# A change to a kernel

A Trainium2 kernel in Tile. Each change is traced through the code before it is run; then its result is given, and at the end why.

## The inputs

From the reference program:

~~~python
D_MODEL = 1024
BATCH = 1
SEQ = 256
DEPTH = 2
HEAD_DIM = 64
A_HEADS = 4
A_CONFIGS = ((128, 1), (512, 4), (2048, 16))
B_HEADS = 4
B_KV_HEADS = 2
B_WINDOW = 128
ROPE_THETA = 150000.0
C_HEADS = 8
C_KV_HEADS = 2
CMP_BLOCK = 32
CMP_STRIDE = 16
CMP_HIDDEN = 256
SEL_BLOCK = 64
SEL_TOPK = 16
C_WINDOW = 512
BLOCK = 128
REL_BUCKETS = 32
REL_MAX_DIST = 2048
D_FF = 4 * D_MODEL
MIX_WIDTH = (A_HEADS + B_HEADS + C_HEADS) * HEAD_DIM
DN_ALPHA = (2 * DEPTH) ** 0.25
DN_BETA = (8 * DEPTH) ** -0.25
LN_EPS = 1e-5
NEG = -1e30
FORCE = 1e4
IN_WIDTHS = (
    A_HEADS * HEAD_DIM, A_HEADS * HEAD_DIM, A_HEADS * HEAD_DIM,
    B_HEADS * HEAD_DIM, B_KV_HEADS * HEAD_DIM, B_KV_HEADS * HEAD_DIM,
    C_HEADS * HEAD_DIM,
    C_KV_HEADS * HEAD_DIM, C_KV_HEADS * HEAD_DIM,
    C_KV_HEADS * HEAD_DIM, C_KV_HEADS * HEAD_DIM,
    C_KV_HEADS * HEAD_DIM, C_KV_HEADS * HEAD_DIM,
    C_HEADS * 3,
)
N_IN = sum(IN_WIDTHS)
_drawn_inputs = setup_inputs
def setup_inputs(seed: int = 0) -> dict:
    key = jax.random.key(seed)
    ks = jax.random.split(key, 16)
    f32 = jnp.float32
    nrm = lambda k, shape, s: jax.random.normal(k, shape, f32) * s
    return {
        "x": nrm(ks[0], (BATCH, SEQ, D_MODEL), 1.0),
        "c": nrm(ks[1], (BATCH, D_MODEL), 1.0),
        "positions": jnp.broadcast_to(jnp.arange(SEQ, dtype=jnp.int32), (BATCH, SEQ)),
        "w_in": nrm(ks[2], (DEPTH, D_MODEL, N_IN), D_MODEL ** -0.5),
        "w_out": nrm(ks[3], (DEPTH, MIX_WIDTH, D_MODEL), DN_BETA * MIX_WIDTH ** -0.5),
        "rel_bias": nrm(ks[4], (REL_BUCKETS, A_HEADS + C_HEADS), 0.2),
        "sinks": nrm(ks[5], (DEPTH, B_HEADS), 1.0),
        "cmp_pos": nrm(ks[6], (DEPTH, 2, CMP_BLOCK, HEAD_DIM), 0.1),
        "cmp_w1": nrm(ks[7], (DEPTH, 2, CMP_BLOCK * HEAD_DIM, CMP_HIDDEN), (CMP_BLOCK * HEAD_DIM) ** -0.5),
        "cmp_w2": nrm(ks[8], (DEPTH, 2, CMP_HIDDEN, HEAD_DIM), CMP_HIDDEN ** -0.5),
        "mlp_w1": nrm(ks[9], (DEPTH, D_MODEL, D_FF), D_MODEL ** -0.5),
        "mlp_w2": nrm(ks[10], (DEPTH, D_FF, D_MODEL), DN_BETA * D_FF ** -0.5),
        "ada_w": nrm(ks[11], (DEPTH, D_MODEL, 6 * D_MODEL), 0.1 * D_MODEL ** -0.5),
        "ada_b": nrm(ks[12], (DEPTH, 6 * D_MODEL), 0.01),
        "ln_g": 1.0 + nrm(ks[13], (DEPTH, 2, D_MODEL), 0.02),
        "ln_b": nrm(ks[14], (DEPTH, 2, D_MODEL), 0.02),
    }
def setup_inputs(seed=0):
    import zlib
    import numpy as np
    out = dict(_drawn_inputs(seed))
    spreads = {}
    factors = {'rel_bias': 4.184, 'sinks': 8.0, 'cmp_pos': 5.082, 'ada_b': 4.644}
    for name, (base, spread) in spreads.items():
        noise = np.random.default_rng([zlib.crc32(name.encode()), seed]).standard_normal(out[name].shape)
        drawn = base * np.exp(spread * noise) if base else spread * noise
        out[name] = __import__('jax').numpy.asarray(drawn.astype(out[name].dtype))
    for name, factor in factors.items():
        out[name] = (out[name] * factor).astype(out[name].dtype)
    return out
~~~

## The kernel

This version passes the check below. Parts that the changes do not touch are left out, as marked.

~~~python
import math
from contextlib import ExitStack
import numpy as np
import concourse.bass as bass
import concourse.tile as tile
from concourse import mybir
from concourse._compat import with_exitstack
F32 = mybir.dt.float32
F32R = mybir.dt.float32r
I32 = mybir.dt.int32
AF = mybir.ActivationFunctionType
OP = mybir.AluOpType
AX = mybir.AxisListType
PSUM = bass.MemoryType.PSUM
DRAM = bass.MemoryType.DRAM
S, D, DEPTH, FF, N_IN = 256, 1024, 2, 4096, 2584
KC = D // 128
NCMP = 15
BIG = 1e30
LN_EPS = 1e-5
RT2 = math.sqrt(2.0)
GELU_C = math.sqrt(2.0 / math.pi)
NTOE = 384
SPARES = (('w', 'P', 'qk'), ('w', 'qk', 'P', 'mx'))
EARLY = 3
FO = (1, 3)
WARM = 8
TURN = 6
ORDER = ('kv0..21s4.3sa5.s.Acb.6.B7C..Ee', '.ts..q0412...ss3s.kva5cb.67AB.E..Ce')
GV = ('v', 'h', 'v', 'v', 'v')
START = ('', 'r', 'e', '', '', '', '', '', 'cbbpb')
GROUPS = ((0, 4, 0), (4, 8, 32))
_c = lambda o, n=64: list(range(o, o + n))
T_TILES = (
    [_c(1792, 128), _c(1920, 128), _c(2048, 128), _c(2304, 128)]
    + [_c(1280 + 64 * g) + _c(1280 + 64 * (g + 4)) for g in range(4)]
    + [_c(768 + 64 * t) + _c(768 + 64 * (t + 2)) for t in range(2)]
    + [_c(1024, 128), _c(0, 128), _c(128, 128), _c(256, 128), _c(384, 128)]
)
VC_COLS = _c(2176, 128) + _c(2432, 128) + _c(2560, 24)
VAB_COLS = _c(512, 256) + _c(1152, 128)
NVC, NVAB = len(VC_COLS), len(VAB_COLS)
_FIRST = [c for t in T_TILES[:10] for c in t] + VC_COLS
NFIRST = len(_FIRST)
_LATE = [("t10", 0, 8, T_TILES[10]), ("vab0", 0, 4, VAB_COLS), ("vab1", 4, 4, VAB_COLS),
         ("t11", 0, 8, T_TILES[11] + T_TILES[12]), ("t13", 0, 8, T_TILES[13] + T_TILES[14])]
CHUNKS = [[(f"k{k}", k, 1, _FIRST) for k in range(KC)] + _LATE,
          [("vc0", 0, 6, VC_COLS), ("vc1", 6, 2, VC_COLS)]
          + [(f"t{t}", 0, 8, T_TILES[t] + T_TILES[t + 1]) for t in (0, 2, 4, 6, 8)] + _LATE]
CHUNK_OFF = [{}, {}]
# ... lines 51 to 55 left out
W_IN_SIZE = _o
MIX_ROWS = ([r for g in range(4) for r in _c(512 + 64 * g) + _c(512 + 64 * (g + 4))]
            + [r for t in range(2) for r in _c(256 + 64 * t) + _c(256 + 64 * (t + 2))]
            + _c(0, 256))
ADA = {1: (1024, 1536, 0, 512), 2: (4096, 4608, 3072, 3584)}
GATE = {3: 2048, 4: 5120}
def _consts():
    i = np.arange(128)
    ident = np.eye(128, dtype=np.float32)
    swap64 = np.zeros((128, 128), np.float32)
    swap64[(i + 64) % 128, i] = 1.0
# ... lines 67 to 75 left out
    freq = (np.float32(150000.0) ** (-np.arange(half, dtype=np.float32) / half)).astype(np.float32)
    frq = freq[i % 32][:, None]
    sgn = np.where(i % 64 < 32, -1.0, 1.0).astype(np.float32)[:, None]
    mhalf = np.full((128, 1), -0.5, np.float32)
    sel = (i[:, None] % 32 == np.arange(32)[None, :]).astype(np.float32)
    vmask = (i[:, None] // 16 == np.arange(8)[None, :]).astype(np.float32)
    return np.concatenate([swap64, swap32, maskb, cmask, cval, frq, sgn, mhalf, sel, vmask, ident[::-1]], axis=1)
def _onehot():
    d = (NTOE - 1 - 127) - np.arange(NTOE) + 0
    d = 255 - np.arange(NTOE)
    dd = np.maximum(d, 1).astype(np.float32)
    large = 16 + (np.log(dd / 16) / math.log(2048 / 16) * 16).astype(np.int32)
    b = np.where(d < 16, np.maximum(d, 0), np.minimum(large, 31))
    out = np.zeros((33, 2, NTOE), np.float32)
# ... lines 90 to 97 left out
CO = dict(swap64=0, swap32=128, maskb=256, cmask=512, cval=544, frq=576, sgn=577, mhalf=578, sel=579, vmask=611, flip=619)
NCO = 747
P1 = dict(c=0, ab0=8, sel2=24, ident=26)
NP1 = 154
P2 = dict(ab=0, ln=48, pos=96, w2=160, sink=672)
NP2 = 680
@with_exitstack
def trunk_kernel(ctx: ExitStack, tc: tile.TileContext, a):
    nc = tc.nc
    pool = lambda name, bufs=1, **k: ctx.enter_context(tc.tile_pool(name=name, bufs=bufs, **k))
# ... lines 108 to 110 left out
    spl = pool("spl", 10)
    att = pool("att")
    sm = pool("sm", 3)
    ps = pool("ps", 2, space=PSUM)
    dr = pool("dr", space=DRAM)
    p1 = cst.tile([128, NP1], F32, name="p1")
    nc.sync.dma_start(p1, a["p1"])
    frs = cst.tile([128, 2], F32, name="frs")
    nc.sync.dma_start(frs, a["co"][:, CO["frq"]:CO["frq"] + 2])
    pi32 = att.tile([128, S], I32, name="pi32", tag="pTc", bufs=2)
    nc.sync.dma_start(pi32, bass.AP(tensor=a["positions"].tensor, offset=a["positions"].offset, ap=[[0, 128], [1, S]]))
    def rawload(src, n=2048):
        t = raw.tile([128, 2048], F32, name="raw", tag="raw")
        nc.sync.dma_start(t[:, :n], src)
        return t
    def flat(src, off, n):
        return bass.AP(tensor=src.tensor, offset=src.offset + off, ap=[[n, 128], [1, n]])
    co = cst.tile([128, NCO], F32, name="co")
    ident = p1[:, P1["ident"]:P1["ident"] + 128]
    sw64, sw32 = co[:, 0:128], co[:, 128:256]
    cc = lambda k, n: co[:, CO[k]:CO[k] + n]
    p2 = cst.tile([128, NP2], F32, name="p2")
    pp = lambda k, o, n: p2[:, P2[k] + o:P2[k] + o + n]
    se = cst.tile([128, 3, KC], F32, name="se")
    cT = p1[:, 0:KC]
    nc.scalar.activation(se[:, 0], cT, AF.Exp, scale=-1.0)
    nc.vector.tensor_scalar(se[:, 0], se[:, 0], 1.0, None, op0=OP.add)
    nc.vector.reciprocal(se[:, 1], se[:, 0])
    nc.vector.tensor_tensor(se[:, 2], cT, se[:, 1], op=OP.mult)
    silu = se[:, 2]
    nc.vector.tensor_scalar(p1[:, 8:24:2], p1[:, 8:24:2], 1.0, None, op0=OP.add)
    crep = cst.tile([128, KC, 32], F32, name="crep")
    nc.vector.tensor_copy(crep, se[:, 2][:, :, None].to_broadcast([128, KC, 32]))
    hT = big.tile([128, 2, KC, S], F32R, name="hT")
    ones = cst.tile([128, 32], F32, name="ones")
    nc.vector.memset(ones, 1.0)
    ROUND = {}
    def gemv_mm(gv, t, kc, j, cols, width, start, stop):
        return nc.tensor.matmul(gv[32 * j:32 * j + 32, :width], crep[:, kc, :], t[:, cols:cols + width],
                         start=start, stop=stop, tile_position=(0, 32 * j), skip_group_check=True)
    SPARE = dict(P=4, qk=3, mx=4, u2=11)
    def parts(t, n, eng=None, tag="w"):
        if tag == "w":
            hi, lo = (spl.tile([128, 1024], F32R, name=k, tag="w")[:, :n] for k in ("whi", "wlo"))
        else:
            m = 512 if tag == "u2" else 1024
            hi, lo = (att.tile([128, m], F32R, name=k, tag=tag, bufs=SPARE[tag])[:, :n] for k in ("whi", "wlo"))
        nc.scalar.activation(hi, t, AF.Copy)
        (eng or nc.vector).tensor_tensor(lo, t, hi.bitcast(F32), op=OP.subtract)
        return hi, lo
    def split(t, rows, n):
        out = []
        for piece in pieces(t, rows, n, out):
            piece()
        return out
    def wide(t, small=False):
        hs = [slice(0, 512), slice(512, 1024)]
        if small:
            return [[parts(t[:, i * 1024 + h * 512:i * 1024 + h * 512 + 512], 512, None, "u2") for h in range(2)]
                    for i in range(2)]
        return [[(hi[:, s], lo[:, s]) for s in hs] for hi, lo in split(t, 2, 1024)]
    def pieces(t, rows, n, out, step=None):
        step = step or 1024 // n
        def piece(i, k):
            def run(eng=None, tag="w"):
                hi, lo = parts(t[:, i * n:(i + k) * n], k * n, eng, tag)
                out.extend((hi[:, j * n:(j + 1) * n], lo[:, j * n:(j + 1) * n]) for j in range(k))
            return run
        return [piece(i, min(step, rows - i)) for i in range(0, rows, step)]
    def gemv(l, r, dve=None, early=0):
        gate = r in GATE
# ... lines 182 to 184 left out
        if both:
            acc = [spl.tile([128, D], F32, name="av", tag="w") for _ in range(2)]
        elif dve:
            acc = [att.tile([128, D], F32, name="qk", tag="qk", bufs=3) for _ in range(1 if gate else 2)]
        ahead = []
        for st in range(KC // nk):
# ... lines 191 to 195 left out
            for k in range(nk):
# ... lines 197 to 213 left out
                if kc == (KC // 2 if both else 0):
                    gv = ps.tile([128, 512], F32, name="gv", tag="pt")
# ... lines 216 to 218 left out
        if dve:
            if not both:
                gv = ps.tile([128, 512], F32, name="gv", tag="pt")
# ... lines 222 to 227 left out
        if gate:
# ... lines 229 to 233 left out
            gd = dr.tile([4, 256], F32, name=f"gd{l}{r}")
            nc.sync.dma_start(gd, rs[0:128:32, :256])
            G = big.tile([128, D], F32, name="G")
# ... lines 237 to 239 left out
        tp = ps.tile([128, 4, 128], F32, name="tp", tag="pt")
        for i in range(4):
            nc.tensor.transpose(tp[:, i, :], rs[:, i * 128:(i + 1) * 128], ident)
        md = sm.tile([128, 4, 4], F32, name="md")
# ... lines 244 to 246 left out
        sb = sm.tile([128, 2, 4, 2], F32, name="sb", bufs=3)
# ... lines 248 to 254 left out
    def filler(k):
        for _ in range(k):
            while fill:
                try:
                    next(fill[0])
                    break
                except StopIteration:
                    fill.pop(0)
    SUMS = []
    def first_h(kc):
        gv = ps.tile([128, 512], F32, name="gv", tag="pt")
        tp = gv[:, 256:512].rearrange("p (b t) -> p b t", b=2)
        t = rawload(a["ada0"][kc])
        if kc % 2 == 0:
            nc.sync.dma_start(x[:, :, kc * 128:kc * 128 + 256], a["x"][:, :, kc * 128:kc * 128 + 256])
        for k in range(KC):
            for s in range(2):
                j = 2 * (k % 2) + s
                end = gemv_mm(gv, t, k, j, (k * 2 + s) * 128, 128, k < 2, k >= KC - 2)
        rs = u2("rs")
        SUMS.append(nc.scalar.activation(rs[:, :128], gv[:, :128], AF.Copy).ins)
        yield end.ins
        for b in range(2):
            nc.tensor.transpose(tp[:, b], x[:, b, kc * 128:kc * 128 + 128], ident)
        nc.tensor.matmul(gv[:, 128:130], rs[:, :128], p1[:, 24:26], start=True, stop=True)
        md = sm.tile([128, 2], F32, name="md0")
        nc.vector.tensor_tensor(md, gv[:, 128:130], p1[:, 8 + 2 * kc:10 + 2 * kc], op=OP.add)
        nc.scalar.activation(hT[:, 0, kc], gv[:, 256:512], AF.Identity, bias=md[:, 1:2], scale=md[:, 0:1])
        h32 = u2("h32")[:, :S]
        nc.vector.tensor_scalar(h32, gv[:, 256:512], md[:, 0:1], md[:, 1:2], op0=OP.mult, op1=OP.add)
        nc.vector.tensor_tensor(hT[:, 1, kc], h32, hT[:, 0, kc].bitcast(F32), op=OP.subtract)
        yield
    def first_load(kc):
        off, _, n = CHUNK_OFF[0][f"k{kc}"]
        src = flat(a["w_in"][0], off, n)
        out = []
        for c, m in ((0, 768), (768, n - 768)):
            t = att.tile([128, 1024], F32, name="w0", tag="mx", bufs=4)
            out.append((t[:, :m], m))
            last = nc.sync.dma_start(t[:, :m], src[:, c:c + m])
        return out, last.ins
    def first_chunk(kc, ts, prs, vs):
        with tc.issue_after(SUMS[kc]):
            ws = [parts(t, m) for t, m in ts]
        for pr, o in enumerate(prs):
            hi, lo = ws[pr // 3]
            for i in range(2):
                c = slice((2 * pr % 6 + i) * 128, (2 * pr % 6 + i + 1) * 128)
                nc.tensor.matmul(o[:, i], hi[:, c], hT[:, 0, kc], start=kc == 0 and i == 0, stop=False,
                                 skip_group_check=True)
                nc.tensor.matmul(o[:, i], hi[:, c], hT[:, 1, kc], start=False, stop=False, skip_group_check=True)
                nc.tensor.matmul(o[:, i], lo[:, c], hT[:, 0, kc], start=False, stop=kc == KC - 1,
                                 skip_group_check=True)
            yield
        hi, lo = (w[:, 512:] for w in ws[1])
        for b, o in enumerate(vs):
            v_mm(o, b, kc, hi, lo)
        yield
    def wchunk(l, name):
        off, nk, n = CHUNK_OFF[l][name]
        t = rawload(flat(a["w_in"][l], off, nk * n), nk * n)
        return split(t, nk, n)
    def t_pair(w, n=2):
        o = ps.tile([128, n, S], F32, name="mm", tag="mm")
        for i in range(n):
            c = slice(i * 128, (i + 1) * 128)
            for kc in range(KC):
                hi, lo = w[kc]
                nc.tensor.matmul(o[:, i], hi[:, c], hT[:, 0, kc], start=kc == 0, stop=False, skip_group_check=True)
                nc.tensor.matmul(o[:, i], hi[:, c], hT[:, 1, kc], start=False, stop=False, skip_group_check=True)
                nc.tensor.matmul(o[:, i], lo[:, c], hT[:, 0, kc], start=False, stop=kc == KC - 1,
                                 skip_group_check=True)
        return o
    def t_pair2(w, dst):
        for i in range(2):
            o = ps.tile([128, 2, S], F32, name="mm2", tag="mm")
            c = slice(i * 128, (i + 1) * 128)
            for kc in range(KC):
                hi, lo = w[kc]
                nc.tensor.matmul(o, hi[:, c], hT[:, :, kc], start=kc == 0, stop=False, skip_group_check=True)
                nc.tensor.matmul(o[:, 0], lo[:, c], hT[:, 0, kc], start=False, stop=kc == KC - 1,
                                 skip_group_check=True)
            nc.scalar.activation(dst[:, i], o[:, 1], AF.Copy)
            nc.vector.tensor_tensor(dst[:, i], dst[:, i], o[:, 0], op=OP.add)
    def v_mm(o, b, kc, hi, lo):
        t = slice(b * 128, (b + 1) * 128)
        nc.tensor.matmul(o, hT[:, 0, kc, t], hi, start=kc == 0, stop=False)
        nc.tensor.matmul(o, hT[:, 0, kc, t], lo, start=False, stop=False)
        nc.tensor.matmul(o, hT[:, 1, kc, t], hi, start=False, stop=kc == KC - 1)
    def v_tile(ws, b, n):
        o = ps.tile([128, n], F32, name="mmv", tag="mm")
        t = slice(b * 128, (b + 1) * 128)
        for x_, w_ in ((0, 0), (1, 0), (0, 1)):
            for kc in range(KC):
                nc.tensor.matmul(o, hT[:, x_, kc, t], ws[kc][w_], start=kc == 0 and x_ + w_ == 0,
                                 stop=kc == KC - 1 and w_ == 1)
        return o
    class Norm:
        def __init__(self, b, halves, G, lnb):
            self.b, self.halves, self.G, self.lnb = b, halves, G, lnb
            self.st = sm.tile([128, 2, 6], F32, name="st")
        def half(self, h):
            self.times(h)
            self.sums(h)
            self.spread(h)
        def times(self, h):
            nc.vector.tensor_tensor(self.halves[h], self.halves[h], self.G[:, h * 512:(h + 1) * 512], op=OP.mult)
        def sums(self, h):
            s = slice(h * 512, (h + 1) * 512)
            nc.vector.scalar_tensor_tensor(self.halves[h], x[:, self.b, s], RT2, self.halves[h], op0=OP.mult, op1=OP.add)
        def spread(self, h):
            nc.vector.bn_stats(self.st[:, h], self.halves[h])
        def stats(self):
            mv = self.mv = sm.tile([128, 2], F32, name="mv")
            nc.vector.bn_aggr(mv, self.st)
            ve = self.ve = sm.tile([128, 4], F32, name="ve")
            nc.vector.tensor_scalar(ve[:, 0:1], mv[:, 1:2], LN_EPS, None, op0=OP.add)
            nc.vector.tensor_scalar(ve[:, 3:4], mv[:, 0:1], -1.0, None, op0=OP.mult)
            nc.gpsimd.tensor_tensor(ve[:, 1:2], ve[:, 0:1], cc("mhalf", 1), op=OP.pow)
        def scaled(self):
            mv, ve = self.mv, self.ve
            r = self.r = new_P().rearrange("p g k -> p (g k)")
            nc.scalar.activation(ve[:, 2:3], ve[:, 3:4], AF.Copy, scale=ve[:, 1:2])
            nc.scalar.activation(r[:, 512:], self.halves[1], AF.Identity, bias=ve[:, 2:3], scale=ve[:, 1:2])
            nc.vector.tensor_scalar(r[:, :512], self.halves[0], mv[:, 0:1], ve[:, 1:2], op0=OP.subtract, op1=OP.mult)
        def keep(self, eng):
            for i, op in enumerate((OP.mult, OP.add)):
                eng.tensor_tensor(x[:, self.b], (self.r, x[:, self.b])[i], self.lnb[:, i], op=op)
        def store(self):
            for h in range(2):
                s = slice(h * 512, (h + 1) * 512)
                nc.sync.dma_start(a["out"][0, self.b * 128:(self.b + 1) * 128, s], x[:, self.b, s])
    def load_ln(l, s):
        t = big.tile([128, 2, D], F32, name="lnb", bufs=1)
        for i, k in enumerate(("ln_g", "ln_b")):
            src = a[k]
            nc.sync.dma_start(t[:, i], bass.AP(tensor=src.tensor, offset=src.offset + (2 * l + s) * D,
                                               ap=[[0, 128], [1, D]]))
        return t
    class MakeH:
        def __init__(self, b, n, sb):
            self.t, self.n, self.sb = slice(b * 128, (b + 1) * 128), n, sb
            self.tp = [None, None]
        def turn(self, jj):
            tp = self.tp[jj] = ps.tile([128, 4, 128], F32, name="tp", tag="pt")
            for i in range(4):
                nc.tensor.transpose(tp[:, i, :], self.n.r[:, (jj * 4 + i) * 128:(jj * 4 + i + 1) * 128], ident)
        def modulate(self, jj):
            tp, sb = self.tp[jj], self.sb
            for i in range(4):
                s_, b_ = sb[:, 0, i, jj:jj + 1], sb[:, 1, i, jj:jj + 1]
                if jj:
                    nc.scalar.activation(tp[:, i], tp[:, i], AF.Identity, bias=b_, scale=s_)
                else:
                    nc.vector.tensor_scalar(tp[:, i], tp[:, i], s_, b_, op0=OP.mult, op1=OP.add)
        def high(self, jj):
            return nc.scalar.activation(hT[:, 0, jj * 4:jj * 4 + 4, self.t], self.tp[jj], AF.Copy)
        def low(self, jj):
            ks = slice(jj * 4, jj * 4 + 4)
            return nc.vector.tensor_tensor(hT[:, 1, ks, self.t], self.tp[jj], hT[:, 0, ks, self.t].bitcast(F32),
                                    op=OP.subtract)
    def transition(products, accs, G, lnb, rnd, weights, spare, work):
        N = [Norm(b, accs[b], G, lnb) for b in range(2)]
        H = [MakeH(b, N[b], ROUND[rnd]) for b in range(2)]
        E = mybir.EngineType
# ... lines 420 to 471 left out
    def last_norm(products, accs, G, lnb):
        N = [Norm(b, accs[b], G, lnb) for b in range(2)]
        E = mybir.EngineType
        def store(n, c0, c1):
            nc.sync.dma_start(a["out"][0, n.b * 128:(n.b + 1) * 128, c0:c1], x[:, n.b, c0:c1])
        def on_pool(n, c0, c1):
            for i, op in enumerate((OP.mult, OP.add)):
                nc.gpsimd.tensor_tensor(x[:, n.b, c0:c1], (n.r[:, c0:c1], x[:, n.b, c0:c1])[i], lnb[:, i, c0:c1], op=op)
            store(n, c0, c1)
        n, m = N
        m.st = sm.tile([128, 4, 6], F32, name="st4", bufs=1)
        with tc.manual_schedule(engines={E.DVE, E.Pool}):
# ... lines 484 to 500 left out
            A = new_P().rearrange("p g k -> p (g k)")[:, :512]
            nc.vector.scalar_tensor_tensor(A, x[:, 1, 512:], RT2, m.halves[1], op0=OP.mult, op1=OP.add)
            Q = [ps.tile([128, 256], F32, name="last", tag="mm") for _ in range(2)]
# ... lines 504 to 512 left out
            nc.scalar.activation(r, Q[1][:, 64:], AF.Identity, bias=m.ve[:, 3:4])
            nc.gpsimd.tensor_tensor(r, r, lnb[:, 0, 832:], op=OP.mult)
            nc.scalar.activation(r, r, AF.Copy, scale=m.ve[:, 1:2])
            nc.gpsimd.tensor_tensor(x[:, 1, 832:], r, lnb[:, 1, 832:], op=OP.add)
            cuts = ((0, 512, m.halves[0]), (512, 768, Q[0]), (768, 832, Q[1][:, :64]))
            for c0, c1, o in cuts:
# ... lines 519 to 523 left out
    bias = cst.tile([128, 12, 256], F32, name="bias")
    cosT = cst.tile([128, S], F32, name="cosT")
    sinT = cst.tile([128, S], F32, name="sinT")
    def bias_rows():
        oh = new_P().rearrange("p g k -> p (g k)")[:33, :2 * NTOE].rearrange("p (g n) -> p g n", g=2)
        nc.sync.dma_start(oh, a["oh"])
        rb = cst.tile([33, 64], F32, name="rb")
        nc.vector.memset(rb, 1.0)
        for h0, n, c in GROUPS:
            nc.sync.dma_start(rb[0:32, c:c + n], a["rel_bias"][:, h0:h0 + n])
        o = ps.tile([128, 512], F32, name="bt", tag="pt")
        for g, (h0, n, c) in enumerate(GROUPS):
            nc.tensor.matmul(o[c:c + 32, :NTOE], rb[:, c:c + 32], oh[:, g, :], start=True, stop=True,
                             tile_position=(0, c), skip_group_check=True)
        v = u2("bv")[:64, :NTOE]
        nc.vector.tensor_copy(v, o[:64, :NTOE])
        out = []
        for g, (h0, n, c) in enumerate(GROUPS):
            d = dr.tile([8, NTOE], F32, name=f"bd{g}")
            nc.gpsimd.dma_start(d[:n], v[c:c + n])
            out.append(d)
        return out
    def bias_tables(bd):
        for g, h0, n in ((1, 4, 4), (1, 8, 4), (0, 0, 4)):
            d = bd[g]
            nc.sync.dma_start(bias[:, h0:h0 + n],
                              bass.AP(tensor=d.tensor, offset=d.offset + (4 * NTOE if h0 == 8 else 0),
                                      ap=[[1, 128], [NTOE, n], [1, 256]]))
            yield
    def rope_tables():
        t = new_P()
        an, k, f = t[:, 0], t[:, 1], t[:, 2]
        nc.vector.tensor_copy(an, pi32)
        nc.vector.tensor_scalar(an, an, frs[:, 0:1], None, op0=OP.mult)
        magic = 1.5 * 2 ** 23
        nc.vector.tensor_scalar(k, an, 1.0 / (2 * math.pi), magic, op0=OP.mult, op1=OP.add)
        nc.vector.tensor_scalar(k, k, magic, None, op0=OP.subtract)
        c1 = 6.28125
        c2 = float(np.round((2 * math.pi - c1) * 2 ** 20) / 2 ** 20)
        c3 = 2 * math.pi - c1 - c2
        for c in (c1, c2, c3):
            nc.vector.scalar_tensor_tensor(an, k, -c, an, op0=OP.mult, op1=OP.add)
        nc.vector.scalar_tensor_tensor(f, an, -1.0, an, op0=OP.mult, op1=OP.max)
        nc.vector.tensor_scalar(f, f, -1.0, math.pi / 2, op0=OP.mult, op1=OP.add)
        nc.scalar.activation(cosT, f, AF.Sin)
        nc.vector.tensor_scalar(k, an, -1.0, math.pi, op0=OP.mult, op1=OP.add)
        nc.vector.tensor_tensor(f, an, k, op=OP.min)
        nc.vector.tensor_scalar(k, an, -1.0, -math.pi, op0=OP.mult, op1=OP.add)
        nc.vector.tensor_tensor(f, f, k, op=OP.max)
        nc.scalar.activation(sinT, f, AF.Sin)
        nc.vector.tensor_scalar(sinT, sinT, frs[:, 1:2], None, op0=OP.mult)
    def softmax_head(s, P, mask, init, negm, den):
        nc.vector.tensor_tensor_reduce(out=P, in0=s, in1=mask, scale=1.0, scalar=init,
                                       op0=OP.add, op1=OP.min, accum_out=negm)
        nc.scalar.activation(P, P, AF.Exp, bias=negm, scale=-1.0, accum_out=den)
    def scale_P(act, P, by):
        if act:
            nc.scalar.activation(P, P, AF.Copy, scale=by)
        else:
            nc.vector.tensor_scalar(P, P, by, None, op0=OP.mult)
    def transposed(P, kb):
        tp = ps.tile([128, 4, 128], F32, name="tp", tag="pt")
        for g in range(4):
            nc.tensor.transpose(tp[:, g, :], P[:, g, kb * 128:(kb + 1) * 128], ident)
        pT = u2("pT")
        nc.scalar.activation(pT, tp.rearrange("p g q -> p (g q)"), AF.Copy)
        return pT
    def u2(name):
        return att.tile([128, 512], F32, name=name, tag="u2", bufs=11)
    def new_P():
        return att.tile([128, 4, S], F32, name="P", tag="P", bufs=4)
    def mixed(MX, chunk, n, src, cnt):
        for i in range(0, cnt, 2):
            m = MX[(chunk + i) // 2]
            hi = m[:, 0, :, n * 128:(n + 1) * 128]
            lo = m[:, 1, :, n * 128:(n + 1) * 128]
            s3 = src[:, i:i + 2, ::-1]
            nc.scalar.activation(hi, s3, AF.Copy)
            nc.vector.tensor_tensor(lo, s3, hi.bitcast(F32), op=OP.subtract)
    def c_unit(C, n, g):
# ... lines 604 to 606 left out
        if n not in C.acc:
            C.acc[n] = ps.tile([128, 4, 128], F32, name="acc", tag="acc")
        P = new_P()
        sx = sm.tile([128, 3, 2, 2], F32, name="sxt")
        ss = [ps.tile([128, 2, nk], F32, name="s", tag="sc") for _ in range(2)]
        for kv in range(2):
            nc.tensor.matmul(ss[kv], C.q[g][hs[kv], qs], C.KK[hs[kv], :, :nk], start=True, stop=True)
        for kv in range(2):
            for br in range(2):
# ... lines 616 to 623 left out
        for kb in range(n + 1):
            pT = transposed(P, kb)
            for br in range(2):
                for kv in range(2):
                    i = 2 * br + kv
                    nc.tensor.matmul(C.acc[n][hs[kv], g], C.vc[:, kb, 64 * i:64 * i + 64],
                                     pT[:, 128 * i:128 * i + 128],
                                     start=g == 0 and br == 0 and kb == 0, stop=False, skip_group_check=True)
    def c_cmp(C, n):
        qs = slice(n * 128, (n + 1) * 128)
        sc = ps.tile([128, 4, 2, 16], F32, name="sc", tag="sc")
        for g in range(4):
            nc.tensor.matmul(sc[:, g], C.q[g][:, qs], KCT, start=True, stop=True)
        t = att.tile([128, 8, 16], F32, name="cs")
        bc = lambda v: v[:, None, :].to_broadcast([128, 8, NCMP])
# ... lines 639 to 642 left out
        sx = sm.tile([128, 3, 8], F32, name="sx")
# ... lines 644 to 655 left out
        tp = ps.tile([128, 4, 128], F32, name="tp", tag="pt")
        nc.tensor.transpose(tp[:, 0, :], PC.rearrange("p h c -> p (h c)"), ident)
        pTc = att.tile([128, 256], F32, name="pTc", tag="pTc", bufs=2)
        pTc = pTc[:, :128]
# ... lines 660 to 664 left out
    def attn_ab(n, which, q_of, k_of, vcols, vtok, MX, l):
        nk = 128 * (n + 1)
        qs = slice(n * 128, (n + 1) * 128)
        P = new_P()
        sx = sm.tile([128, 4, 4], F32, name="sxt2")
        for pr in range(2):
            s = ps.tile([128, 2, nk], F32, name="s", tag="sc")
# ... lines 672 to 688 left out
        acc = ps.tile([128, 2, 128], F32, name="acc2", tag="acc")
# ... lines 690 to 707 left out
    PC = cst.tile([128, 8, 16], F32, name="PC")
    nc.vector.memset(PC, 0.0)
    KCT = cst.tile([128, 2, 16], F32, name="KCT")
    nc.vector.memset(KCT, 0.0)
    nsink = [cst.tile([128, 4], F32, name=f"nsink{l}") for l in range(DEPTH)]
    def compress(l, ct, C):
        Fs = [u2("F").rearrange("p (c a b) -> p c a b", c=16, a=2) for _ in range(2)]
        v = att.tile([128, 4, 32], F32, name="u", bufs=1)
        for i, F in enumerate(Fs):
            nc.gpsimd.memset(F.rearrange("p c a b -> p (c a) b")[:, :, NCMP:], 0.0)
            sw = ps.tile([128, S], F32, name="sw", tag="pt")
# ... lines 719 to 730 left out
        for i, F in enumerate(Fs):
            o = ps.tile([128, S], F32, name="cp", tag="mm")
            for half in range(2):
                t = rawload(a["cmp_w1"][l, i, half])
                for c in range(8):
                    ch = half * 8 + c
                    j = ch % 4
                    nc.tensor.matmul(o[32 * j:32 * j + 32], F[:, ch].rearrange("p a b -> p (a b)"), t[:, c * 256:(c + 1) * 256],
                                     start=ch < 4, stop=ch >= 12, skip_group_check=True, tile_position=(0, 32 * j))
            pt = att.tile([128, S], F32, name="cpt", bufs=1)
            nc.scalar.activation(pt, o, AF.Copy)
            hid = ps.tile([128, 2, 32], F32, name="hid", tag="sc")
            for half in range(2):
                nc.tensor.matmul(hid[:, half], pt[:, half * 128:(half + 1) * 128], cc("sel", 32),
                                 start=True, stop=True)
            nc.vector.tensor_copy(v[:, 2 * i:2 * i + 2], hid)
            yield
        w = att.tile([128, 4, 32], F32, name="uw", bufs=1)
        nc.vector.tensor_tensor(w, v, v, op=OP.mult)
# ... lines 750 to 752 left out
        gK = att.tile([128, 2, 32], F32, name="gK", bufs=1)
        nc.vector.scalar_tensor_tensor(gK, w[:, 0:2], 1.0, v[:, 0:2], op0=OP.add, op1=OP.mult)
        gV = att.tile([128, 2, 4, 32], F32, name="gV", bufs=1)
# ... lines 756 to 759 left out
        o = ps.tile([128, 64], F32, name="cv", tag="sc")
        for kv in range(2):
            hs = slice(64 * kv, 64 * kv + 64)
            for half in range(2):
                nc.tensor.matmul(o[hs, :16], w2[:, 0, half], gK[:, half, 16 * kv:16 * kv + 16],
                                 start=half == 0, stop=half == 1, skip_group_check=True)
        for kv in range(2):
            hs = slice(64 * kv, 64 * kv + 64)
            nc.vector.tensor_scalar(KCT[hs, kv, :NCMP], o[hs, :NCMP], 0.5, None, op0=OP.mult)
        o = ps.tile([128, 64], F32, name="cv2", tag="sc")
        for half in range(2):
            nc.tensor.matmul(o, gV[:, half].rearrange("p g c -> p (g c)"), w2[:, 1, half],
                             start=half == 0, stop=half == 1)
        vcr = u2("vcr").rearrange("p (g k d) -> p g k d", g=4, k=2)
        nc.vector.scalar_tensor_tensor(vcr.rearrange("p g k d -> p (g k) d"), o[:, None, :].to_broadcast([128, 8, 64]),
                                       0.5, cc("vmask", 8)[:, :, None].to_broadcast([128, 8, 64]),
                                       op0=OP.mult, op1=OP.mult)
        C.vcr = vcr
        yield
    def turned(v):
        return v.rearrange("p g (n t) -> p g n t", n=2)[:, :, :, ::-1]
    def rope(o, n, scale, turn=False):
        t = u2("ct").rearrange("p (n t) -> p n t", n=2)[:, :n]
        nc.scalar.activation(t, o, AF.Copy, scale=scale)
        r = u2("rp").rearrange("p (n t) -> p n t", n=2)[:, :n]
        for i in range(n):
            w = slice(i, i + 1)
            sw = ps.tile([128, S], F32, name="sw", tag="pt")
            nc.tensor.matmul(sw, sw32, t[:, i], start=True, stop=True)
            nc.vector.tensor_tensor(turned(r[:, w]) if turn else r[:, w], *(
                v[:, None].rearrange("p g (n t) -> p g n t", n=2) if turn else v[:, None] for v in (sw, sinT)), op=OP.mult)
            nc.vector.tensor_tensor(t[:, i], t[:, i], cosT, op=OP.mult)
            if turn:
                rn = r[:, w].rearrange("p g (n t) -> p g n t", n=2)
                nc.vector.tensor_tensor(rn, rn, turned(t[:, w]), op=OP.add)
            else:
                nc.vector.tensor_tensor(r[:, i], r[:, i], t[:, i], op=OP.add)
        return r
    def qk():
        return att.tile([128, 4, S], F32, name="qk", tag="qk", bufs=3)
    QS = -0.125
    x = big.tile([128, 2, D], F32, name="x")
    warm = ps.tile([128, 512], F32, name="warm", tag="pt")
    for i in range(WARM):
        nc.tensor.matmul(warm[:, :128], ident, ident, start=True, stop=True)
    rope_tables()
    prs = [ps.tile([128, 2, S], F32, name="mm", tag=t)
           for t in ("pt", "sc", "sc", "mm", "mm")]
    vs = [ps.tile([128, NVC], F32, name="mmv", tag="acc") for _ in range(2)]
    btab = iter(())
    for kc in range(KC + 1):
        h = first_h(kc) if kc < KC else iter(())
        if kc == 0:
            next(h)
            w0, _ = first_load(0)
        if kc:
            ch = first_chunk(kc - 1, w0, prs, vs)
            end = next(h, None)
            if kc < KC:
                w0, loaded = first_load(kc)
            for _ in range(FO[1]):
                next(ch)
            if FO[0] and end:
                with tc.issue_after(end):
                    next(ch)
            next(h, None)
            next(h, None)
            for _ in ch:
                pass
        else:
            next(h)
        for j in START[kc]:
            if j == "r":
                btab = bias_tables(bias_rows())
            elif j == "e":
                nc.scalar.activation(se[:, 0], sinT[:, 0:KC], AF.Exp)
            else:
                with tc.issue_after(loaded):
                    if j == "c":
                        nc.sync.dma_start(co, a["co"])
                    elif j == "p":
                        nc.sync.dma_start(p2, a["p2"])
                    else:
                        next(btab)
    for l in range(DEPTH):
        nc.vector.tensor_scalar(nsink[l], pp("sink", 4 * l, 4), -1.0, None, op0=OP.mult)
    fill += [gemv(0, 3, GV[0]), gemv(0, 2, GV[1])]
    for l in range(DEPTH):
        C = type("C", (), {})()
        C.acc = {}
        vc = C.vc = u2("vc").rearrange("p (n t) -> p n t", n=2)
        gt = C.gt = att.tile([128, 2, 24], F32, name="gt")
        ge = att.tile([128, 2, 24], F32, name="ge")
        def vc_out(b, o):
            nc.scalar.activation(vc[:, b], o[:, :256], AF.Copy)
            nc.scalar.activation(ge[:, b], o[:, 256:], AF.Exp, scale=-1.0)
        def gates():
            o = ps.tile([128, 2, 24], F32, name="go", tag="pt")
            nc.tensor.matmul(o, cc("flip", 128), ge, start=True, stop=True)
            nc.vector.tensor_scalar(gt, o, 1.0, None, op0=OP.add)
            nc.vector.reciprocal(gt, gt)
        KK = C.KK = u2("KK").rearrange("p (n t) -> p n t", n=2)
        qC = qk()
        C.q = [qC[:, g] for g in range(4)]
        ct = u2("ct").rearrange("p (n t) -> p n t", n=2)
        vab = att.tile([128, 2, NVAB], F32, name="vab")
        B = {}
        def vab_out():
            ws = wchunk(l, "vab0") + wchunk(l, "vab1")
            for b in range(2):
                nc.scalar.activation(vab[:, b], v_tile(ws, b, NVAB), AF.Copy)
        def bk_out():
            B["k"] = rope(t_pair(wchunk(l, "t10"), 1), 1, 1.0)[:, 0]
        def q_out(i, o):
            nc.scalar.activation(turned(qC[:, 2 * i:2 * i + 2]), o.rearrange("p g (n t) -> p g n t", n=2), AF.Copy,
                                 scale=QS)
        def a_out(i):
            if i == 0:
                B["a"] = qk()
            o, dst = t_pair(wchunk(l, ("t11", "t13")[i])), B["a"][:, 2 * i:2 * i + 2]
            if i == 0:
                o, dst = o.rearrange("p g (n t) -> p g n t", n=2), turned(dst)
            nc.scalar.activation(dst, o, AF.Copy, scale=(QS, 1.0)[i])
        def b_unit(n):
            attn_ab(n, "b", lambda h: B["q"][64 * (h // 2):64 * (h // 2) + 64, h % 2],
                    lambda h: B["k"][64 * (h // 2):64 * (h // 2) + 64], 256, vab, MX, l)
        def a_unit(n):
            attn_ab(n, "a", lambda h: B["a"][64 * (h % 2):64 * (h % 2) + 64, h // 2],
                    lambda h: B["a"][64 * (h % 2):64 * (h % 2) + 64, 2 + h // 2], 0, vab, MX, l)
        MX = C.MX = [att.tile([128, 2, 2, S], F32R, name="mx", tag="mx", bufs=4) for _ in range(4)]
        if l == 0:
# ... lines 891 to 896 left out
            nc.scalar.activation(ct, prs[0], AF.Copy)
            B["q"] = rope(prs[4], 2, QS, True)
            cmp = compress(l, ct, C)
            next(cmp)
            step = lambda: next(cmp)
            jobs = dict(k=bk_out, v=vab_out, s=step, a=lambda: a_out(0), A=lambda: a_out(1))
        else:
            ws, wk, wq = [], [], []
            before = []
            for name, out in (("vc0", ws), ("vc1", ws), ("t2", wk), ("t4", wq)):
                off, nk, n = CHUNK_OFF[l][name]
                before += pieces(rawload(flat(a["w_in"][l], off, nk * n), nk * n), nk, n, out)
            def rows(w, dst, scale, step=1):
                def run(b):
                    t = u2("kr")[:, :256]
                    nc.scalar.activation(t, v_tile(w, b, 256), AF.Copy, scale=scale)
                    tp = ps.tile([128, 4, 128], F32, name="tp", tag="acc")
                    for i in range(2):
                        nc.tensor.transpose(tp[:, i], t[:, i * 128:(i + 1) * 128], ident)
                    return lambda: nc.scalar.activation(dst[:, :, b * 128:(b + 1) * 128][:, :, ::step], tp[:, :2], AF.Copy)
                return run
            end = finish((l, 1), before, SPARES[1], (lambda b: vc_out(b, v_tile(ws, b, NVC)), rows(wk, KK, 1.0),
                                                     rows(wq, qC[:, 0:2], QS, -1)))
            fill.append(gemv(1, 3, GV[2]))
# ... lines 921 to 924 left out
            with tc.issue_after(end[0]), tc.issue_after(end[1]):
                q_out(1, t_pair(wchunk(l, "t6")))
            def ct_out():
                nc.scalar.activation(ct, t_pair(wchunk(l, "t0")), AF.Copy)
            def bq_out():
                B["q"] = rope(t_pair(wchunk(l, "t8")), 2, QS, True)
            cmp = compress(l, ct, C)
            step = lambda: next(cmp)
            jobs = dict(t=ct_out, q=bq_out, k=bk_out, v=vab_out, s=step, a=lambda: a_out(0), A=lambda: a_out(1))
        for i in range(8):
# ... lines 935 to 945 left out
        accs = [[ps.tile([128, 512], F32, name="wo", tag=t) for _ in range(2)] for t in ("mm", "sc")]
        WO = []
        def wo(b, c, h):
            c2, k = divmod(c, 2)
            hi, lo = WO[c][h]
            mh, ml = MX[c2][:, 0, k, b * 128:(b + 1) * 128], MX[c2][:, 1, k, b * 128:(b + 1) * 128]
            o = accs[b][h]
            nc.tensor.matmul(o, mh, hi, start=c == 0, stop=False)
            nc.tensor.matmul(o, mh, lo, start=False, stop=False)
            nc.tensor.matmul(o, ml, hi, start=False, stop=c == 7)
# ... lines 956 to 961 left out
        NG = FF // 256
        W1, W2, FT = {}, {}, {}
        def w1_steps(g):
            W1[g] = []
            return pieces(rawload(a["mlp_w1"][l, g]), 8, 256, W1[g])
        def load_w1(g):
            for p in w1_steps(g):
                p()
        def new_f():
            return att.tile([128, 2, 2, S], F32R, name="mx", tag="mx", bufs=4)
        def m1_rows(g, b):
# ... lines 973 to 978 left out
            tp = ps.tile([128, 4, 128], F32, name="tp", tag="acc")
# ... lines 980 to 982 left out
            def parts_out():
                nc.scalar.activation(FT[g][:, 0, :, ts], tp[:, :2], AF.Copy)
                nc.vector.tensor_tensor(FT[g][:, 1, :, ts], tp[:, :2], FT[g][:, 0, :, ts].bitcast(F32), op=OP.subtract)
            return parts_out
        def m1(g):
            load_w1(g)
            f = FT[g] = new_f()
            rs = new_P().rearrange("p (a k) t -> p a k t", a=2)
            t_pair2(W1[g], rs[:, 0])
            nc.scalar.activation(rs[:, 0], rs[:, 0], AF.Relu)
            nc.scalar.activation(rs[:, 1], rs[:, 0], AF.Square)
            nc.scalar.activation(f[:, 0], rs[:, 1], AF.Copy)
            nc.vector.tensor_tensor(f[:, 1], rs[:, 1], f[:, 0].bitcast(F32), op=OP.subtract)
        def load_w2(g):
            W2[g] = wide(rawload(a["mlp_w2"][l, g]), g == NG - 3)
        def m2(g, i, b, h, apart=None, s=slice(0, 512), l=l):
            f = FT[g]
            t = slice(b * 128, (b + 1) * 128)
            o = accs[b][h] if apart is None else apart
            hi, lo = (w[:, s] for w in W2[g][i][h])
            ends = [(NG - 1, 1)] + ([(NG - 4, 1)] if (l, b, h) == (DEPTH - 1, 1, 1) else [])
            first, lastk = (g, i) == ((0, 0) if apart is None else (NG - 3, 0)), (g, i) in ends
            nc.tensor.matmul(o, f[:, 0, i, t], hi, start=first, stop=False)
            nc.tensor.matmul(o, f[:, 0, i, t], lo, start=False, stop=False)
            nc.tensor.matmul(o, f[:, 1, i, t], hi, start=False, stop=lastk)
        before = [p for g in range(EARLY) for p in w1_steps(g)]
# ... lines 1009 to 1015 left out
        accs = [[ps.tile([128, 512], F32, name="m2", tag=t) for _ in range(2)] for t in ("acc", "sc")]
# ... lines 1017 to 1074 left out
    p1 = [c.reshape(KC, 128).T, ab0.reshape(16, 128).T, sel2, np.eye(128, dtype=np.float32)]
# ... lines 1076 to 1089 left out
def kernel(**inputs):
# ... lines 1091 to 1094 left out
    for name, v in _layout(inputs).items():
        arrays[f"in_{name}_dram"] = v
        args[name] = nc.dram_tensor(f"in_{name}_dram", v.shape, mybir.dt.from_np(v.dtype), kind="ExternalInput").ap()
    args["out"] = nc.dram_tensor("out_0_dram", (1, S, D), F32, kind="ExternalOutput").ap()
# ... lines 1099 to 1103 left out
~~~

## The check

Each version is built for the chip and then run in the instruction-level simulator with its race detector on. The run must end, and the outputs must be finite and agree with the reference within bounds. A version can fail by a data race, a semaphore race, a deadlock, NaN or inf, wrong values, a read of memory that it has not written, or a refusal by the build. The simulator fills memory that was never written with NaN and refuses most reads of bytes that still belong to an earlier tile. Tile gives a tile its slot at its first write; tiles of one tag take their slots in the order in which the code first writes them, while other ready work may be reordered; a deadlock over slots is found when the kernel is built. The race detector takes semaphore waits and drains, with what follows from them, as order. Queue order serves between TensorE's matmuls and transposes, except in the row-tile case below; on another engine it does not order a compute instruction's write after an earlier compute instruction's read, whatever the distance. It also counts as data races, when nothing orders them, two engines on one PSUM bank and 32-partition quadrant, reads included; two matmuls from different row tiles of one tiling mode into one bank and quadrant; and two Pool instructions in which different Q7 cores both read or both write the same 16 partitions, the cores being counted from each operand's start partition. A wait on an engine's compute instruction covers its earlier compute instructions. Most reads of SBUF or PSUM bytes last written under another tensor's name are refused, padding included.

## Change 1, to the kernel above

~~~diff
--- before.py
+++ after.py
@@ -28,7 +28,8 @@
 TURN = 6
 ORDER = ('kv0..21s4.3sa5.s.Acb.6.B7C..Ee', '.ts..q0412...ss3s.kva5cb.67AB.E..Ce')
 GV = ('v', 'h', 'v', 'v', 'v')
-START = ('', 'r', 'e', '', '', '', '', '', 'cbbpb')
+START = ('o', 'r', 'e', '', '', '', '', '', 'cbbp')
+FILL = (1, 3)
 GROUPS = ((0, 4, 0), (4, 8, 32))
 _c = lambda o, n=64: list(range(o, o + n))
 T_TILES = (
@@ -114,11 +115,11 @@
     ps = pool("ps", 2, space=PSUM)
     dr = pool("dr", space=DRAM)
     p1 = cst.tile([128, NP1], F32, name="p1")
-    nc.sync.dma_start(p1, a["p1"])
+    nc.scalar.dma_start(p1, a["p1"])
+    pi32 = att.tile([128, S], I32, name="pi32", tag="pTc", bufs=2)
+    nc.gpsimd.dma_start(pi32[0:1], bass.AP(tensor=a["positions"].tensor, offset=a["positions"].offset, ap=[[S, 1], [1, S]]))
     frs = cst.tile([128, 2], F32, name="frs")
-    nc.sync.dma_start(frs, a["co"][:, CO["frq"]:CO["frq"] + 2])
-    pi32 = att.tile([128, S], I32, name="pi32", tag="pTc", bufs=2)
-    nc.sync.dma_start(pi32, bass.AP(tensor=a["positions"].tensor, offset=a["positions"].offset, ap=[[0, 128], [1, S]]))
+    nc.gpsimd.dma_start(frs, a["co"][:, CO["frq"]:CO["frq"] + 2])
     def rawload(src, n=2048):
         t = raw.tile([128, 2048], F32, name="raw", tag="raw")
         nc.sync.dma_start(t[:, :n], src)
@@ -550,11 +551,14 @@
                               bass.AP(tensor=d.tensor, offset=d.offset + (4 * NTOE if h0 == 8 else 0),
                                       ap=[[1, 128], [NTOE, n], [1, 256]]))
             yield
-    def rope_tables():
+    def rope_tables(o):
         t = new_P()
-        an, k, f = t[:, 0], t[:, 1], t[:, 2]
-        nc.vector.tensor_copy(an, pi32)
-        nc.vector.tensor_scalar(an, an, frs[:, 0:1], None, op0=OP.mult)
+        an, k, f, g = (t[:, i] for i in range(4))
+        row = u2("row")[0:1]
+        nc.vector.memset(row[:, S:S + 128], 1.0)
+        nc.vector.tensor_copy(row[:, :S], pi32[0:1])
+        nc.tensor.matmul(o, row[:, S:S + 128], row[:, :S], start=True, stop=True)
+        nc.vector.tensor_scalar(an, o, frs[:, 0:1], None, op0=OP.mult)
         magic = 1.5 * 2 ** 23
         nc.vector.tensor_scalar(k, an, 1.0 / (2 * math.pi), magic, op0=OP.mult, op1=OP.add)
         nc.vector.tensor_scalar(k, k, magic, None, op0=OP.subtract)
@@ -565,13 +569,15 @@
             nc.vector.scalar_tensor_tensor(an, k, -c, an, op0=OP.mult, op1=OP.add)
         nc.vector.scalar_tensor_tensor(f, an, -1.0, an, op0=OP.mult, op1=OP.max)
         nc.vector.tensor_scalar(f, f, -1.0, math.pi / 2, op0=OP.mult, op1=OP.add)
+        nc.vector.tensor_scalar(k, an, -1.0, math.pi, op0=OP.mult, op1=OP.add)
+        nc.vector.tensor_tensor(g, an, k, op=OP.min)
+        nc.vector.tensor_scalar(k, an, -1.0, -math.pi, op0=OP.mult, op1=OP.add)
+        nc.vector.tensor_tensor(g, g, k, op=OP.max)
+        yield
         nc.scalar.activation(cosT, f, AF.Sin)
-        nc.vector.tensor_scalar(k, an, -1.0, math.pi, op0=OP.mult, op1=OP.add)
-        nc.vector.tensor_tensor(f, an, k, op=OP.min)
-        nc.vector.tensor_scalar(k, an, -1.0, -math.pi, op0=OP.mult, op1=OP.add)
-        nc.vector.tensor_tensor(f, f, k, op=OP.max)
-        nc.scalar.activation(sinT, f, AF.Sin)
+        nc.scalar.activation(sinT, g, AF.Sin)
         nc.vector.tensor_scalar(sinT, sinT, frs[:, 1:2], None, op0=OP.mult)
+        yield
     def softmax_head(s, P, mask, init, negm, den):
         nc.vector.tensor_tensor_reduce(out=P, in0=s, in1=mask, scale=1.0, scalar=init,
                                        op0=OP.add, op1=OP.min, accum_out=negm)
@@ -800,9 +806,12 @@
     QS = -0.125
     x = big.tile([128, 2, D], F32, name="x")
     warm = ps.tile([128, 512], F32, name="warm", tag="pt")
-    for i in range(WARM):
-        nc.tensor.matmul(warm[:, :128], ident, ident, start=True, stop=True)
-    rope_tables()
+    def warm_up(n):
+        for i in range(n):
+            nc.tensor.matmul(warm[:, :128], ident, ident, start=True, stop=True)
+    warm_up(WARM)
+    rt = rope_tables(warm[:, 256:512])
+    next(rt)
     prs = [ps.tile([128, 2, S], F32, name="mm", tag=t)
            for t in ("pt", "sc", "sc", "mm", "mm")]
     vs = [ps.tile([128, NVC], F32, name="mmv", tag="acc") for _ in range(2)]
@@ -811,6 +820,7 @@
         h = first_h(kc) if kc < KC else iter(())
         if kc == 0:
             next(h)
+            warm_up(FILL[0])
             w0, _ = first_load(0)
         if kc:
             ch = first_chunk(kc - 1, w0, prs, vs)
@@ -828,8 +838,11 @@
                 pass
         else:
             next(h)
+            warm_up(FILL[1])
         for j in START[kc]:
-            if j == "r":
+            if j == "o":
+                next(rt)
+            elif j == "r":
                 btab = bias_tables(bias_rows())
             elif j == "e":
                 nc.scalar.activation(se[:, 0], sinT[:, 0:KC], AF.Exp)
@@ -841,6 +854,8 @@
                         nc.sync.dma_start(p2, a["p2"])
                     else:
                         next(btab)
+    EARLY_W = {"t10": wchunk(0, "t10"), "vab0": wchunk(0, "vab0")}
+    next(btab)
     for l in range(DEPTH):
         nc.vector.tensor_scalar(nsink[l], pp("sink", 4 * l, 4), -1.0, None, op0=OP.mult)
     fill += [gemv(0, 3, GV[0]), gemv(0, 2, GV[1])]
@@ -865,11 +880,11 @@
         vab = att.tile([128, 2, NVAB], F32, name="vab")
         B = {}
         def vab_out():
-            ws = wchunk(l, "vab0") + wchunk(l, "vab1")
+            ws = (EARLY_W.pop("vab0", None) or wchunk(l, "vab0")) + wchunk(l, "vab1")
             for b in range(2):
                 nc.scalar.activation(vab[:, b], v_tile(ws, b, NVAB), AF.Copy)
         def bk_out():
-            B["k"] = rope(t_pair(wchunk(l, "t10"), 1), 1, 1.0)[:, 0]
+            B["k"] = rope(t_pair(EARLY_W.pop("t10", None) or wchunk(l, "t10"), 1), 1, 1.0)[:, 0]
         def q_out(i, o):
             nc.scalar.activation(turned(qC[:, 2 * i:2 * i + 2]), o.rearrange("p g (n t) -> p g n t", n=2), AF.Copy,
                                  scale=QS)
~~~

### Trace

1. Hunks in order.
- Constants: `START[0]` becomes `'o'`, the last entry drops its final `b`, and `FILL = (1, 3)` is new.
- Head: `p1` loads from the ACT queue. `pi32[0:1]` (one row, tag `pTc`) and `frs` load from the Pool queue.
- `rope_tables(o)`: now a generator. It adds `row` (tag `u2`), a K=1 matmul into `o`, and plane `g = t[:, 3]`, with the Sin calls after a `yield`.
- Warm-up: `warm_up(n)` reuses `warm` (tag `pt`), `o = warm[:, 256:512]`, and `next(rt)` runs once.
- Loop: `warm_up(1)` and `warm_up(3)` at kc 0, and the job `"o"`.
- After the loop: `EARLY_W` splits `t10` and `vab0` (tags `raw`, `w`), then `next(btab)`.
- `vab_out` and `bk_out` pop from `EARLY_W`.

2. Loads. `nc.gpsimd.dma_start(pi32[0:1], ... ap=[[S, 1], [1, S]])` moves 256 int32 into one row. Source and destination were already one dtype on the HWDGE queue, so nothing is cast. `frs` is `[128, 2]` F32 from F32 columns 576 and 577, as before. The Trainium skill states that a plain load may issue from SP, ACT or GpSimd and that completion is by semaphore. Tile derives those semaphores from the tile accesses. Does anything still read the 127 rows of `pi32` that are no longer written? The only printed reader is `nc.vector.tensor_copy(row[:, :S], pi32[0:1])`, which reads row 0. Closed by that line.

3. `row`. `u2("row")[0:1]` has 512 columns. The memset writes 256..383 and the copy writes 0..255, converting int32 to fp32. The matmul reads `row[:, S:S + 128]` as `[1, 128]` and `row[:, :S]` as `[1, 256]`. Both ranges are written under this name, and columns 384..511 are not read. The output is `[128, 256]`, 1.0 times the position; integers up to 255 survive any fp32 matmul path. Both operands are SBUF F32 starting at partition 0, and 256 columns are 1 KiB, inside one bank.

4. `warm` as a bank. It is 512 fp32, exactly 2 KiB. The eight warm matmuls write columns 0..127 and the K=1 matmul writes 256..511, both with `start=True, stop=True`. Does a later `start=True` destroy `o` before DVE reads it? `first_mm` clears bits over the bank, not data, and nothing here accumulates, so the values in 256..511 survive. Does DVE's `tensor_scalar(an, o, ...)` collide with `warm_up(FILL[0])` in the same bank? The accesses are on one tile, and Tile serializes same-bank pairs of two engines within a tensor; the fill matmul waits for the DVE read. Different row tiles? Every matmul here starts at row 0. The K=1 one can occupy a smaller row group than the 128-row ones, but that is another tiling mode, not two row tiles of one mode, and the written columns are disjoint. That leaves a little doubt and no fault.

5. `pt` slots, two of them. First writes: `warm` slot 0, `gv` of kc 0 slot 1. `warm` now lives until `warm_up(FILL[1])`, after the second `next(h)` of kc 0. At kc 1, `end = next(h, None)` first-writes `gv` for kc 1, which needs a slot. Then `next(ch)` first-writes `prs[0]`, which needs the other.
Could `warm` be kept alive by something after them? Its last access is the three matmuls at kc 0, which need only `ident` and the DVE read. `gv` of kc 0 is last read by `h32`, also at kc 0. Both slots free without depending on a later tile. At kc 1 `prs[0]` keeps one slot, and `gv` of kc 1, `bt`, `gv` of kc 2 and so on take turns in the other, as before. No cycle.

6. Trig values. The old code reused `f` after the cosine; the new one writes the sine argument into `g`. `f = pi/2 - |an|` stays intact across the yield. `g = min(an, pi - an)`, then `max(g, -an - pi)`, matches the old sequence. `t` is `[128, 4, S]`, so index 3 exists. `k` is rewritten after DVE reads, tracked by Tile. The P tag has four buffers; `t` and later `oh` are the only printed P tiles in this phase.

7. Generator calls. The first `next(rt)` stops before the Sins; `"o"` at kc 0 writes `cosT` and `sinT`. The reader `"e"` at kc 2 is traced later, as are the `rope` calls. Every table therefore has its writer before its first reader. `bias_tables` yields three times: `bb` at kc 8 takes two, and the new `next(btab)` takes the third, `(0, 0, 4)`, which writes `bias[:, 0:4]`. `btab` was built at kc 1. The last load leaves the `issue_after(loaded)` block, which removes only a scheduling edge. All twelve bias rows are written before layer 0 is traced.

8. `EARLY_W` slots. For `t10`, nk 8 and n 128 give step 8: one piece, two `w` tiles. For `vab0`, nk 4 and n 384 give step 2: two pieces, four `w` tiles. Six of ten are held. Does something ahead of their readers need more than four? The chunks before them take four tiles each and are released by matmuls that need none of the new tiles. `first_chunk(7)` plus the six makes ten, which fits even without a release. Next come the left-out layer 0 lines and `next(cmp)`; the printed part of `compress` allocates no `w`.

9. The readers. `ORDER[0]` begins `kv`, so by its letters `bk_out` comes first and frees two, then `vab_out` adds `wchunk(l, "vab1")`: nk 4, four tiles, eight held. That matches the old peak inside `vab_out`. The loop that interprets `ORDER` is left out. The `raw` tiles of the two early loads are released by their own splits, so they block no later `rawload`.

10. Identity of the weights. Layer 0 pops `"t10"` and `"vab0"`, non-empty lists, so `or` is not taken. In layer 1 `pop(..., None)` gives None and `wchunk(1, ...)` runs with l = 1. `vab0` carries 4 chunks and `vab1` 4 more, eight for `ws[kc]`; `t10` has eight for `w[kc]`. No stale layer 0 weight reaches layer 1.

11. Other neighbours. The added DVE operations start at partition 0, so no two inputs lie in different quadrants. The Pool additions are DMAs, not partition compute. SBUF grows by no tag, since `row`, `g` and the early weights use existing slots. `FILL` is distinct from the list `fill`.

12. Weighing. No certain fault was found. The riskiest new access is the DVE read of `warm[:, 256:512]` while TensorE keeps writing columns 0..127 of that bank; Tile's same-bank serialization within one tensor closes it. What remains is the longer hold on six `w` slots across left-out lines, where the printed counts leave room. The forecast is that the version passes.

Verdict before the run: it passes the check (chance of passing: 86 in 100).

### Result

The version passed the check.

## Why change 1 passed

A near version read memory that it had not written, or went out of bounds:

~~~text
RuntimeError: Attempt to read data for sbuf tensor bias_97 (id: 15) accessed memory that's uninitialized
~~~

From that version to this one:

~~~diff
--- before.py
+++ after.py
@@ -856,4 +856,5 @@
                         next(btab)
     EARLY_W = {"t10": wchunk(0, "t10"), "vab0": wchunk(0, "vab0")}
+    next(btab)
     for l in range(DEPTH):
         nc.vector.tensor_scalar(nsink[l], pp("sink", 4 * l, 4), -1.0, None, op0=OP.mult)
~~~

The easiest place to break was the bias table. `bias_tables` is a generator that issues one DMA per trip over `((1, 4, 4), (1, 8, 4), (0, 0, 4))`, so each `next(btab)` fills one third of `bias`. Change 1 cuts `START`'s last entry from `'cbbpb'` to `'cbbp'`, which leaves two of those calls in the loop: `bias[:, 4:8]` and `bias[:, 8:12]`. The third, `bias[:, 0:4]`, comes only from the added `next(btab)` after `EARLY_W`, ahead of the layer loop.

The near version differs by that line alone. A generator that is not resumed issues nothing, so no instruction wrote `bias[:, 0:4]`, and the simulator stopped at a read of `bias_97` that was uninitialized. The reader is likely the bias use of the A heads in `attn_ab`, whose lines are left out; the message does not name the instruction. The rule comes from the check: a version can fail by a read of memory that it has not written.

The other risk, DVE reading `warm[:, 256:512]` while later warm matmuls write columns 0..127 of that bank, is closed because both belong to one tensor, on which Tile serializes same-bank pairs of two engines.

On a chip. No chip run of this version is shown, and a pass in the simulator leaves that open.

The trace in hindsight. The forecast was right. Step 7 decided it: it counted two `b` jobs plus the added call against three yields and named `(0, 0, 4)` as the third. Step 12 ranked the PSUM read as riskiest, but the near run shows the table call was what a small slip broke. Step 9's "That matches the old peak inside `vab_out`" agrees with the printed counts, eight tiles for the two `vab` halves before and after, provided that `t10` is consumed first; that order rests on the unseen `ORDER` loop, as the step itself says. Step 4's row-tile doubt ended with "a little doubt"; the pass settles it for the simulator only. Step 8's slot count spans left-out lines; the build found no cycle.

To carry over. When a change moves calls of a generator that issues loads, count its yields against every remaining `next`, and match each yield's slice to the buffer's readers.
